# A change to a kernel

A Trainium2 kernel in Tile. Each change is traced through the code before it is run; then its result is given, and at the end why.

## The inputs

From the reference program:

~~~python
D_MODEL = 1024
BATCH = 1
SEQ = 1024
DEPTH = 1
GRID_W = 64
CTX_LEN = 256
NA_HEADS = 8
NA_HEAD_DIM = 64
NA_WIN_H = 8
NA_WIN_W = 16
RET_HEADS = 4
RET_QK_DIM = 128
RET_V_DIM = 256
RET_CHUNK = 128
D_FF = int(math.ceil(8 * D_MODEL / 3 / 128)) * 128
CONV_W = 3
ROPE_BASE = 10000.0
EPS = 1e-6
NA_W = NA_HEADS * NA_HEAD_DIM
RET_QK_W = RET_HEADS * RET_QK_DIM
RET_V_W = RET_HEADS * RET_V_DIM
IN_SPLITS = [NA_W, NA_W, NA_W, RET_QK_W, RET_QK_W, RET_V_W, RET_V_W, D_MODEL, D_MODEL]
IN_COLS = sum(IN_SPLITS)
IN_OFFSETS = [int(o) for o in np.cumsum(IN_SPLITS)[:-1]]
kernel_name = "hybrid_natten_retention_convffn_dit"
_drawn_inputs = setup_inputs
def setup_inputs(seed: int = 0) -> dict:
    key = jax.random.key(seed)
    ks = jax.random.split(key, 20)
    def nrm(k, shape, s):
        return jax.random.normal(k, shape, jnp.float32) * s
    base_decay = jnp.asarray(np.log(1.0 - 2.0 ** (-5.0 - np.arange(RET_HEADS))), jnp.float32)
    return {
        "x": nrm(ks[0], (BATCH, SEQ, D_MODEL), 1.0),
        "c": nrm(ks[1], (BATCH, D_MODEL), 1.0),
        "ctx": nrm(ks[2], (BATCH, CTX_LEN, D_MODEL), 1.0),
        "c_ctx": nrm(ks[3], (D_MODEL,), 1.0),
        "w_ada": nrm(ks[4], (DEPTH, D_MODEL, 6 * D_MODEL), 0.5 * D_MODEL ** -0.5),
        "b_ada": nrm(ks[5], (DEPTH, 6 * D_MODEL), 0.01),
        "norm1_g": 1.0 + nrm(ks[6], (DEPTH, D_MODEL), 0.01),
        "w_in": nrm(ks[7], (DEPTH, D_MODEL, IN_COLS), D_MODEL ** -0.5),
        "na_rpb": nrm(ks[8], (DEPTH, NA_HEADS, 2 * NA_WIN_H - 1, 2 * NA_WIN_W - 1), 0.1),
        "ret_log_decay_fwd": base_decay[None] * (1.0 + nrm(ks[9], (DEPTH, RET_HEADS), 0.05)),
        "ret_log_decay_bwd": base_decay[None] * (1.0 + nrm(ks[10], (DEPTH, RET_HEADS), 0.05)),
        "w_proj_na": nrm(ks[11], (DEPTH, NA_W, D_MODEL), NA_W ** -0.5),
        "w_proj_ret": nrm(ks[12], (DEPTH, RET_V_W, D_MODEL), RET_V_W ** -0.5),
        "w_out": nrm(ks[13], (DEPTH, D_MODEL, D_MODEL), D_MODEL ** -0.5),
        "norm2_g": 1.0 + nrm(ks[14], (DEPTH, D_MODEL), 0.01),
        "w_up": nrm(ks[15], (DEPTH, D_MODEL, 2 * D_FF), D_MODEL ** -0.5),
        "conv_w": nrm(ks[16], (DEPTH, CONV_W, 2 * D_FF), CONV_W ** -0.5),
        "conv_b": nrm(ks[17], (DEPTH, 2 * D_FF), 0.01),
        "w_down": nrm(ks[18], (DEPTH, D_FF, D_MODEL), D_FF ** -0.5),
        "final_norm_g": 1.0 + nrm(ks[19], (D_MODEL,), 0.01),
    }
def setup_inputs(seed=0):
    import zlib
    import numpy as np
    out = dict(_drawn_inputs(seed))
    spreads = {}
    factors = {'b_ada': 5.403,
     'norm1_g': 8.0,
     'na_rpb': 8.0,
     'norm2_g': 8.0,
     'conv_b': 8.0,
     'final_norm_g': 5.673}
    for name, (base, spread) in spreads.items():
        noise = np.random.default_rng([zlib.crc32(name.encode()), seed]).standard_normal(out[name].shape)
        drawn = base * np.exp(spread * noise) if base else spread * noise
        out[name] = __import__('jax').numpy.asarray(drawn.astype(out[name].dtype))
    for name, factor in factors.items():
        out[name] = (out[name] * factor).astype(out[name].dtype)
    return out
~~~

## The kernel

This version passes the check below. Parts that the changes do not touch are left out, as marked.

~~~python
from contextlib import nullcontext
import concourse.bass as bass
import concourse.tile as tile
from concourse import mybir
from concourse._compat import with_exitstack
from concourse.masks import make_identity
F32 = mybir.dt.float32
F32R = mybir.dt.float32r
AF = mybir.ActivationFunctionType
ALU = mybir.AluOpType
AX = mybir.AxisListType
PSUM = bass.MemoryType.PSUM
DRAM = bass.MemoryType.DRAM
P = 128
D = 1024
KB = D // P
T = 1024
NTB = T // P
C = 256
NCB = C // P
GW = 64
GR = T // GW
NJ = 8
NA_HEADS = 8
HD = 64
NPAIR = NA_HEADS // 2
RH = 4
DV = 256
FF = 2816
NF = FF // P
# ... lines 31 to 35 left out
def tile_hybrid_layer(ctx, tc: tile.TileContext, io, dbg=None):
    nc = tc.nc
    vec, act, pool, pe, sync = nc.vector, nc.scalar, nc.gpsimd, nc.tensor, nc.sync
    def sb(name, side, bufs=1):
        return tc.alloc_tile_pool(name=name, bufs=bufs, side=side, reuse_waits="tile")
    def ps(name, side, bufs=1):
        return tc.alloc_tile_pool(name=name, bufs=bufs, side=side, space=PSUM, reuse_waits="tile")
    dram = tc.alloc_tile_pool(name="dram", bufs=1, space=DRAM)
    d_ona = dram.tile([GR, NJ, 8, NPAIR * P], F32, name="d_ona")
# ... lines 45 to 47 left out
    d_gate = dram.tile([2 * KB, 2, P, 512], F32, name="d_gate")
    d_pn = dram.tile([KB, 2, P, 512], F32, name="d_pn")
# ... lines 50 to 53 left out
    d_w = dram.tile([NF // 2, 4, P, 512], F32, name="d_w")
# ... lines 55 to 62 left out
    ident = cpool.tile([P, P], F32, name="ident")
# ... lines 64 to 67 left out
    wpool = sb("wstream", "left")
    def split(hi, lo, src, lo_eng=None):
        act.copy(hi, src)
        (lo_eng or vec).tensor_tensor(lo, src, hi.bitcast(F32), ALU.subtract)
    def rawload(src, pin=lambda ins: ins):
        raw = wpool.tile([P, 512], F32, tag="raw", bufs=3, name="raw")
        pin(sync.dma_start(raw, src))
        return raw
    def wtile():
        return wpool.tile([P, 2, 512], F32R, tag="wc", bufs=6, name="wc")
    def wload(src, lo_eng=None, into=None):
        raw = rawload(src)
        wc = into if into is not None else wtile()
        split(wc[:, 0], wc[:, 1], raw, lo_eng)
        return wc
# ... lines 83 to 94 left out
    def mm_a(out, wcs, hi, lo):
        for _ in chain(out, wcs, hi, lo):
            pass
# ... lines 98 to 103 left out
    hxpool = sb("hx", "left")
# ... lines 105 to 121 left out
    def s_tile(tag, bufs, n=D):
# ... lines 123 to 134 left out
    def low(grid, half, kb, dt):
        p, n = (hxpool, 512) if grid else (hcpool, C)
        return p.tile([P, n], dt, tag=f"low{half}{kb}", name="low")
    for kb in (*range(KB // 2, KB), *range(KB // 2)):
        for half in range(2):
            hx[0][kb, half] = hxpool.tile([P, 512], F32R, tag=f"high{half}{kb}", name="hx0")
            xT[True, kb, half] = low(True, half, kb, F32)
    for kb in range(KB):
        xT[False, kb, 0] = low(False, 0, kb, F32)
    def p_tile(tag):
        return p0.tile([P, 512], F32, tag=tag, bufs=2 if tag == "tp" else 3, name=tag)
# ... lines 146 to 149 left out
        grid, half, i = tb < NTB, tb // 4 % 2 if tb < NTB else 0, tb % 4 if tb < NTB else tb - NTB
        for n, kb in enumerate(kbs):
# ... lines 152 to 154 left out
    copy = {"act": act.copy, "vec": vec.tensor_copy}
# ... lines 156 to 162 left out
        return x if (grid, half, kb) in moved else tps[grid, half, kb][:, : x.shape[-1]]
# ... lines 164 to 167 left out
        act.activation(h, turned(grid, half, kb), AF.Identity, bias=sh, scale=a)
    def mod_v(grid, half, kb, v=None):
# ... lines 170 to 193 left out
            arow[g] = p_tile("tp")
# ... lines 195 to 201 left out
        acolT[g] = p_tile("tp")
# ... lines 203 to 210 left out
        for kb in (2 * g, 2 * g + 1):
# ... lines 212 to 257 left out
    def mm_tile():
        return pmm.tile([P, 512], F32, tag="mm", bufs=2, name="mm")
    gate_list = [(db, br) for db in range(KB) for br in range(2)]
    spilled = {}
# ... lines 262 to 266 left out
    def gate_fill(p, tag, bufs, g, wg):
        db, br = g
        for half in range(2):
            m = mm_tile()
            yield from chain(m, wg, hxs(0, half), hxs(1, half), STEP)
            t = p.tile([P, 512], F32, tag=tag, bufs=bufs, name="gs")
            act.copy(t, m)
            sync.dma_start(d_gate[db * 2 + br, half], t)
            if half:
                spilled[g] = True
            yield
# ... lines 278 to 280 left out
    NK = T + C
# ... lines 282 to 288 left out
    def place_lows():
        for i in range(2):
            kls.append([na.tile([P, NK], F32R, name=f"kL{i}{h}") for h in range(2)])
# ... lines 292 to 350 left out
    class Unit:
# ... lines 352 to 358 left out
        def scores(self):
            j, nl, nt, k0, pair = self.j, self.nl, self.nt, self.g0 * P, self.pair
# ... lines 361 to 364 left out
            self.Pm = Pm = [na.tile([P, 640], F32, tag="P", bufs=2, name="P") for _ in range(2)]
# ... lines 366 to 409 left out
        def output(self):
# ... lines 411 to 418 left out
            pr = self.pair.pr
# ... lines 420 to 425 left out
    late = tc.keep_in_program_order
    def ada_col2(i):
        w = ada2[i]
        late(vec.scalar_tensor_tensor(w, w, 1.0, cs2[0], ALU.mult, ALU.mult, accum_out=col[:, 16 + i : 17 + i]))
# ... lines 430 to 459 left out
    nraw, nxt = {}, {}
# ... lines 461 to 463 left out
        nxt[i] = place if i else wtile()
# ... lines 465 to 476 left out
    def ctx_mm(t):
        m = mt[0, t, 2] = mm_tile()
        mm_a(m[:, :C], first[t], hcs(0), hcs(1))
    ch = {}
    with tc.manual_schedule():
# ... lines 482 to 788 left out
        s0.release()
        na = sb("na", "right")
        for shape, dt, tag, bufs in (
# ... lines 792 to 794 left out
            ([P, NJ + NCB, 2, 2, HD], F32R, "V", 1),
# ... lines 796 to 799 left out
        ):
            na.tile(shape, dt, tag=tag, bufs=bufs, name=tag)
        place = na.tile([P, NJ + NCB, 2, 2, HD], F32R, tag="V", bufs=1, name="place").rearrange("p g h i d -> p (g h i d)")
        place = place[:, 0:1024].rearrange("p (i n) -> p i n", i=2)
        place_lows()
        pairs.append(Pair(0))
# ... lines 806 to 825 left out
        p0.release()
        pmm = ps("mm_ps", "left")
        pna = ps("na_ps", "right")
        pairs.append(Pair(1))
# ... lines 830 to 846 left out
        ev_lo(1, 2, 0)
        ev_hi(2, 2, 0)
    bcol, gcol = cst["b"], cst["g"]
    lg = cst["lg"]
    pairs[0].load_bias()
    gates = []
    def prefetch(pr, t):
        if pr < NPAIR:
            blocks[pr, t] = load_block(pr, t)
        elif len(fill) < NA_FILL:
            gates.append(gate_load())
    def filler():
        for pr in range(1, NPAIR):
            if pr > 1:
                pairs.append(Pair(pr))
            for t in range(3):
                for half in (0, 1, 2) if t else (0, 1) if pr > 1 else ():
                    yield from pairs[pr].proj({t: blocks[pr, t]}, t, half)
                prefetch(pr + 1, t)
        while gates:
            g = gates.pop(0)
            yield from gate_fill(na, "gs", 1, *g)
            prefetch(NPAIR, 0)
    pieces = filler()
    for t in (1, 2):
# ... lines 872 to 877 stand in the diff
        u1 = us[i - 1] if 1 <= i <= NPAIR * NJ else None
        u2 = us[i - 2] if i >= 2 else None
        if i == 0:
# ... lines 881 to 886 stand in the diff
            u1.transp(0)
        piece()
        if u1:
            u1.transp(1)
        if live:
            pair = pairs[i // NJ]
            if i % NJ == 0 and i:
                pair.load_bias()
            us.append(Unit(pair, i % NJ))
            us[i].scores()
        if u2:
# ... lines 898 to 910 stand in the diff
    cosT = rc.tile([P, NTB + 1, 2, 32], F32, name="rope")
    sync.dma_start(cosT, io["rope"])
    Dm = rc.tile([P, RH, P], F32, name="Dm")
    def decay_masks():
        dtab = rt.tile([P, 4, P], F32, tag="dtab", bufs=1, name="dtab")
        sync.dma_start(dtab, io["dtab"])
        for h in range(RH):
            f, b = lg[:, 0, h : h + 1], lg[:, 1, h : h + 1]
            e1 = rt.tile([P, P], F32, tag="A0", bufs=1, name="e1")
            act.activation(e1, dtab[:, 0], AF.Exp, scale=f)
            act.activation(Dm[:, h], dtab[:, 1], AF.Exp, scale=b)
            vec.scalar_tensor_tensor(e1, e1, RKS, dtab[:, 2], ALU.mult, ALU.mult)
            vec.scalar_tensor_tensor(Dm[:, h], Dm[:, h], RKS, dtab[:, 3], ALU.mult, ALU.mult)
            vec.tensor_tensor(Dm[:, h], Dm[:, h], e1, ALU.add)
    class Head:
        def __init__(self, h):
            self.h = h
            fwd = h % 2 == 0
            self.order = list(range(NTB)) if fwd else list(range(NTB - 1, -1, -1))
            self.back = self.order[::-1]
            self.ci = 0 if fwd else 1
            self.oi = 1 - self.ci
            self.wr = []
            for kb in range(KB):
                t = rt.tile([P, 2, 512], F32R, tag="wx", bufs=2, name="wx") if kb >= 6 else None
                self.wr.append(wload(io["w_ret"][h, kb], into=t))
            self.init = [rt.tile([P, DV], F32, tag=f"init{i}", bufs=2, name=f"init{i}") for i in range(2)]
# ... lines 938 to 943 left out
        def front(self, i):
            src, tb = (hcp, i) if i < NCB else (hxp, self.order[i - NCB])
            c0 = P if i < NCB else 0
            m = mm_tile()
            for kb in range(KB):
# ... lines 949 to 951 left out
                if kb in (2, 5):
                    yield
            vtag = f"c{i}" if i < NCB else tb
            self.v[i] = v = rt.tile([P, 2, DV], F32R, tag=f"v{vtag}", bufs=1, name="v")
            act.copy(v[:, 0], m[:, 256:512])
            vec.tensor_tensor(v[:, 1], m[:, 256:512], v[:, 0].bitcast(F32), ALU.subtract)
            r0 = rt.tile([P, 2, 2, 2, 32], F32, tag="r0", bufs=2, name="r0")
            self.r0[i] = r0f = r0.rearrange("p q a t i -> p q (a t i)")
            if i < NCB:
                act.copy(r0f[:, 1], m[:, P : 2 * P])
                return
            r1 = rt.tile([P, 2, 2, 2, 32], F32, tag="r1", bufs=2, name="r1")
            mv = m[:, 0:256].rearrange("p (q a t i) -> p q a t i", q=2, a=2, t=2)
            for a, ti in ((0, tb), (1, NTB)):
# ... lines 966 to 971 left out
        def turn(self, i):
            if i < NCB:
                return
            tb = self.order[i - NCB]
            tp = prt.tile([P, 2, P], F32, tag="s", bufs=2, name="tp")
            for q in range(2):
                pe.transpose(tp[:, q], self.r0[i][:, q], ident)
            self.qk[tb] = qkt = rt.tile([P, 2, 2, P], F32R, tag=f"qk{tb}", bufs=1, name="qk")
            act.copy(qkt[:, 0], tp)
            vec.tensor_tensor(qkt[:, 1], tp, qkt[:, 0].bitcast(F32), ALU.subtract)
        def state(self, i):
            k, v = self.r0[i][:, 1], self.v[i]
            kz = rt.tile([P, 2, 2, P], F32R, tag="kz", bufs=2, name="kz")
            dS = prt.tile([P, 2, DV], F32, tag="w", bufs=2, name="dS")
            need = {NCB: (self.ci,), NCB + NTB - 1: (self.oi,)}.get(i, (0, 1))
            for d in need:
                act.activation(kz[:, d, 0], k, AF.Copy, scale=self.dec(d))
                vec.scalar_tensor_tensor(kz[:, d, 1], k, self.dec(d), kz[:, d, 0].bitcast(F32), ALU.mult, ALU.subtract)
            for d in need:
                mm3(dS[:, d], kz[:, d, 0], kz[:, d, 1], v[:, 0], v[:, 1], True, True)
# ... lines 992 to 1000 left out
            n = i - NCB
            tb = self.order[n]
            if n + 1 < NTB:
                nx = self.order[n + 1]
                s = rt.tile([P, DV], F32, tag=f"st{nx}", bufs=1, name="st")
                vec.scalar_tensor_tensor(s, self.sts[tb], self.dec(4 + self.ci), dS[:, self.ci], ALU.mult, ALU.add)
                self.sts[nx] = s
            if n > 0:
                d = rt.tile([P, DV], F32, tag=f"ds{tb}", bufs=1, name="ds")
                act.copy(d, dS[:, self.oi])
                self.dss[tb] = d
        def mix_a(self, n):
# ... lines 1013 to 1015 left out
            SS = rt.tile([P, 2, 2, DV], F32R, tag="SS", bufs=1, name="SS")
            for i, s in ((self.ci, self.sts[tb]), (self.oi, run)):
                act.copy(SS[:, 0, i], s)
                pool.tensor_tensor(SS[:, 1, i], s, SS[:, 0, i].bitcast(F32), ALU.subtract)
            if n + 1 < NTB:
                self.run = rt.tile([P, DV], F32, tag="run", bufs=2, name="run")
# ... lines 1022 to 1024 left out
            A0 = rt.tile([P, P], F32, tag="A0", bufs=1, name="A0")
            self.A[n] = A = rt.tile([P, 2, P], F32R, tag="Ahl", bufs=2, name="A")
            vec.tensor_tensor(A0, Ap, Dm[:, self.h], ALU.mult)
            split(A[:, 0], A[:, 1], A0)
# ... lines 1029 to 1031 left out
            self.o[n] = o = rt.tile([P, DV], F32, tag="o", bufs=3, name="o")
            act.activation(o, Q[:, 0], AF.Copy, scale=self.dec(2))
            vec.scalar_tensor_tensor(o, Q[:, 1], self.dec(3), o, ALU.mult, ALU.add)
        def mix_b(self, n):
            A, v, o = self.A[n], self.v[self.order.index(self.back[n]) + NCB], self.o[n]
# ... lines 1037 to 1039 left out
            bs = rt.tile([P, 6], F32, tag="bs", bufs=2, name="bs")
            mvr = rt.tile([P, 4], F32, tag="mvr", bufs=2, name="mvr")
# ... lines 1042 to 1045 left out
            vec.tensor_scalar(o, o, mvr[:, 0:1], mvr[:, 3:4], ALU.subtract, ALU.mult)
        def mix_c(self, n):
            tb, o = self.back[n], self.o[n]
            tp = prt.tile([P, 2, P], F32, tag="s", bufs=2, name="tpo")
            for b in range(2):
                pe.transpose(tp[:, b], o[:, b * P : (b + 1) * P], ident)
            h = self.h
            end = h == RH - 1 and n >= NTB - 2
            if end:
                ot = wpool.tile([P, 512], F32, tag="raw", bufs=3, name="oe")[:, : 2 * P].rearrange("p (b t) -> p b t", b=2)
            else:
                ot = rt.tile([P, 2, P], F32, tag="ot", bufs=2, name="ot")
            act.copy(ot, tp)
            stores.append((d_oret[2 * h : 2 * h + 2, :, tb * P : (tb + 1) * P].rearrange("b p t -> p b t"), ot))
            if not end:
                sync.dma_start(*stores.pop())
    stores = []
    class Mix:
        def __init__(self, head):
            self.head, self.n = head, 0
        def a(self):
            if self.n < NTB:
                self.head.mix_a(self.n)
        def b(self):
            if 0 <= self.n - 1 < NTB:
                self.head.mix_b(self.n - 1)
        def c(self):
            if 0 <= self.n - 2 < NTB:
# ... lines 1074 to 1101 stand in the diff
        step()
        if mix:
            mix.a()
            mix.b()
        step()
        if head:
            head.turn(i)
        if mix:
            mix.c()
        step()
        for _ in main:
# ... lines 1113 to 1120 stand in the diff
    for h in range(RH):
        head = Head(h)
        for i in range(NCB + NTB):
            slot(head.front(i), mix, *last)
            if i == 0:
                mix = Mix(last[0]) if h else None
            last = (head, i)
# ... lines 1128 to 1136 stand in the diff
        for _ in range(n):
            next(it, None)
            yield
    slot(pieces_of(tl, 2), mix, *last)
# ... lines 1141 to 1149 stand in the diff
    hcpool.release()
    rr = sb("gate_raws", "right")
    tg = sb("hx_sums", "right")
    onap = sb("onap", "right")
    ap_ = sb("ada2", "right")
    pg = ps("gate_ps", "right")
    KH = KB // 2
    def g_ps(name):
        return pg.tile([P, 512], F32, tag="g", bufs=6, name=name)
# ... lines 1159 to 1166 stand in the diff
            kb, c0 = k + KH * i, half * 512
            b[i, half] = t = g_raw("b")
            late(pool.tensor_tensor(t, hxp(0, kb, c0, 512).bitcast(F32), hxp(1, kb, c0, 512).bitcast(F32), ALU.add))
        b11, b12, b21, b22 = b[0, 0], b[0, 1], b[1, 0], b[1, 1]
        for c, o, x, y in (("T1", b11, b12, b11), ("T3", b12, b22, b12), ("T2", b22, b22, b11), ("T4", b21, b21, b22)):
            late(vec.tensor_tensor(o, x, y, ALU.subtract))
        yield
        for c, src in (("T2", b22), ("T1", b11), ("T3", b12), ("T4", b21)):
# ... lines 1175 to 1193 stand in the diff
    def with_vec(ins):
        prev = next(i for i in reversed(nc.cur_bb.bb.instructions) if i.engine == mybir.EngineType.DVE)
        tc.add_manual_dep(ins.ins, prev.name, mybir.DependencyInfo(mybir.DependencyClass.Sync, mybir.DependencyReason.DATA))
    class Seven:
        loaded = False
        def load(self, pin=lambda ins: ins):
            self.loaded = True
            self.a21, self.a22, self.a11, self.a12 = [self.raw(self.src[b, i]) for b, i in ((1, 0), (1, 1), (0, 0), (0, 1))]
            self.s1, self.s2, self.s3, self.s4 = (self.raw(None) for _ in range(4))
            pin(pool.tensor_tensor(self.s1, self.a21, self.a22, ALU.add))
            pool.tensor_tensor(self.s2, self.s1, self.a11, ALU.subtract)
            pool.tensor_tensor(self.s3, self.a11, self.a21, ALU.subtract)
            pool.tensor_tensor(self.s4, self.a12, self.s2, ALU.subtract)
        def fetch(self, b, half):
            pass
        def prod(self, bank, a, c, first, last):
            w = wtile()
            split(w[:, 0], w[:, 1], a)
            for k, (xh, xl) in enumerate(self.moving(c)):
                open3(bank, w[:, 0, k * P : (k + 1) * P], w[:, 1, k * P : (k + 1) * P], xh, xl, first and k == 0, last and k == KH - 1)
        def add(self, b, half, bank, x):
            vec.tensor_tensor(self.dst(b, half), bank, x, ALU.add)
            self.done(b, half)
        def step(self, n):
            if n == 0:
                if not self.loaded:
                    self.load()
                self.banks()
                self.p1, self.u2, self.u3 = (self.tmp() for _ in range(3))
                self.prod(self.X, self.a11, "B11", True, False)
                act.copy(self.p1, self.X)
# ... lines 1225 to 1246 left out
    HALVES = {"B11": (0, 0), "B21": (KH, 0), "B22": (KH, 1)}
    def interleaved(n0, n):
        return [(i, k) for _, i, k in sorted((7 * i + 2 * k, i, k) for i in range(n0, n) for k in range(7))]
    class Gates(Seven):
        def __init__(self, kind, n):
            self.kind, self.n = kind, n
            w = io["w_rg" if kind == "ret" else "w_gate"]
            self.src = {(b, i): w[n, b, i] for b in range(2) for i in range(2)}
            self.c = {}
        def raw(self, src):
            t = g_raw("wr")
            if src is not None:
                sync.dma_start(t, src)
            return t
        def tmp(self):
            return gr.tile([P, 512], F32, tag="p", bufs=6, name="pu")
        def banks(self):
            self.X, self.Y, self.Z = (g_ps("u") for _ in range(3))
        def moving(self, c):
            if c[0] == "T":
                return [(hxT[c][0][:, k], hxT[c][1][:, k]) for k in range(KH)]
            k0, half = HALVES[c]
            return [(hxp(0, k0 + k, half * 512, 512), hxp(1, k0 + k, half * 512, 512)) for k in range(KH)]
        def dst(self, b, half):
            self.c[b, half] = gr.tile([P, 512], F32, tag="c", bufs=5, name="c")
            return self.c[b, half]
        def c11(self):
            self.done(0, 0, self.dst(0, 0), self.X)
        def fetch(self, b, half):
            if self.kind == "ret" or b == 0:
                self.o = gr.tile([P, 512], F32, tag="o", bufs=2, name="o")
                sync.dma_start(self.o, d_oret[2 * self.n + b, :, half * 512 : half * 512 + 512] if self.kind == "ret" else d_pn[self.n, half])
        def done(self, b, half, t=None, src=None):
            t = self.c[b, half]
            src, n, cs = t if src is None else src, self.n, slice(half * 512, half * 512 + 512)
            act.activation(t, src, AF.Silu if self.kind == "ret" else AF.Sigmoid)
            if self.kind == "ret" or b == 0:
                vec.tensor_tensor(t, t, self.o, ALU.mult)
# ... lines 1285 to 1310 stand in the diff
    a2 = cpool.tile([P, KB], F32, name="a2")
    pool.tensor_scalar(a2, col[:, 32:40], 1.0, None, ALU.add)
    pool.tensor_tensor(a2, a2, gcol[:, 1], ALU.mult)
    tpa = g_ps("tpa")
    pe.transpose(tpa[:32, :P], col[:, 16:48], ident)
    arow = ap_.tile([32, P], F32, name="arow")
    act.copy(arow, tpa[:32, :P])
# ... lines 1318 to 1344 stand in the diff
    gpool = [sb(f"gates{i}", "right") for i in range(2)]
    def gtile(half, dt, name):
        return gpool[half].tile([P, 512], dt, tag="g", bufs=2 * KB + 1, name=name)
    sg = {}
    def merge_load(db, halves=(0, 1)):
        for half in halves:
            sg[db, 0, half] = gtile(half, F32, "sg")
            sync.dma_start(sg[db, 0, half], d_pn[db, half])
            sg[db, 1, half] = t = gtile(half, F32, "sg")
            sync.dma_start(t, d_gate[2 * db + 1, half])
            if (db, 1) in spilled:
                act.activation(t, t, AF.Sigmoid)
    wop = sb("wout", "right")
    gate1 = wop.tile([P, D], F32, name="gate1")
# ... lines 1359 to 1393 stand in the diff
        wo[kb, 0] = wload(io["w_out"][0, kb], into=t)
    hxpool.release()
    pg.release()
    pmm.release()
    h2p = sb("h2", "left")
    h2 = [[h2p.tile([P, 2, 512], F32R, tag="h2", bufs=KB, name="h2a") for _ in range(KB)], None]
    op = sb("outp", "right")
    po = ps("out_ps", "left")
    pu = [ps("u_ps0", "right")]
    for kb in (6, 7, 0, 1, 2, 3, 4, 5):
        t = (wop if kb >= 6 else op).tile([P, 2, 512], F32R, tag="wx", bufs=2, name="wx") if kb >= 4 else None
        wo[kb, 1] = wload(io["w_out"][1, kb], into=t)
    def out_proj(tb):
        half, ts = tb // 4, slice((tb % 4) * P, (tb % 4 + 1) * P)
        x1 = op.tile([P, D], F32, tag="x1", bufs=3, name="x1")
        xr = op.tile([P, D], F32, tag="xn", bufs=2, name="xn")
        sync.dma_start(x1, io["x"][tb * P : (tb + 1) * P])
        for dh in range(2):
            cs = slice(dh * 512, dh * 512 + 512)
            m = po.tile([P, 512], F32, tag="o", bufs=2, name="om")
            for kb in range(KB):
                wc = wo[kb, dh]
                h_, l_ = mg[kb, half]
                mm3(m, h_[:, ts], l_[:, ts], wc[:, 0], wc[:, 1], kb == 0, kb == KB - 1)
            vec.tensor_tensor(xr[:, cs], m, gate1[:, cs], ALU.mult)
            vec.tensor_tensor(x1[:, cs], xr[:, cs], x1[:, cs], ALU.add)
        sync.dma_start(d_x1[tb * P : (tb + 1) * P], x1)
        ss = op.tile([P, 2], F32, tag="ss", bufs=2, name="ss")
        act.activation(xr, x1, AF.Square, accum_out=ss[:, 0:1])
        vec.tensor_scalar(ss[:, 0:1], ss[:, 0:1], 1.0 / D, EPS, ALU.mult, ALU.add)
        pool.tensor_tensor(ss[:, 1:2], ss[:, 0:1], mhalf[:, 0:1], ALU.pow)
        vec.tensor_scalar(xr, x1, ss[:, 1:2], None, ALU.mult)
        return xr
    def norm_out(tb, xr):
        half, ts = tb // 4, slice((tb % 4) * P, (tb % 4 + 1) * P)
        if tb == 4:
            h2[1] = [(gtile(0, F32R, "h2h"), gtile(0, F32R, "h2l")) for _ in range(KB)]
# ... lines 1431 to 1434 left out
        for kg in range(2):
            tp = po.tile([P, 4, P], F32, tag="t", bufs=2, name="tp2")
            for k in range(4):
                pe.transpose(tp[:, k], xr[:, (kg * 4 + k) * P : (kg * 4 + k + 1) * P], ident)
            for k in range(4):
                kb = kg * 4 + k
                t = h2[half][kb]
                h_, l_ = (t[:, 0, ts], t[:, 1, ts]) if half == 0 else (t[0][:, ts], t[1][:, ts])
                a, sh = a2[:, kb : kb + 1], col[:, 24 + kb : 25 + kb]
                act.activation(h_, tp[:, k], AF.Identity, bias=sh, scale=a)
                v = vr[:, kb]
                vec.tensor_scalar(v, tp[:, k], a, sh, ALU.mult, ALU.add)
                vec.tensor_tensor(l_, v, h_.bitcast(F32), ALU.subtract)
# ... lines 1448 to 1451 left out
        vec.tensor_tensor(b11, b12, b11, ALU.subtract)
        vec.tensor_tensor(b12, b22, b12, ALU.subtract)
        vec.tensor_tensor(b22, b22, b11, ALU.subtract)
        vec.tensor_tensor(b21, b21, b22, ALU.subtract)
        for c, t in enumerate((b11, b22, b12, b21)):
            sync.dma_start(d_t[c, tb - 4], t)
    xr = None
    for tb in range(NTB):
        nx = out_proj(tb)
        if tb:
            norm_out(tb - 1, xr)
        xr = nx
    def up(u, wu, half):
        h = h2[half]
        hi, lo = ([t[:, i] for t in h] if half == 0 else [t[i] for t in h] for i in range(2))
        mm_a(u[:, half * 512 : half * 512 + 512], wu, lambda k: hi[k], lambda k: lo[k])
    def up_load(j, br):
        return [wload(io["w_up"][j, br, i]) for i in range(2)]
    def u_tile(n):
        return pu[n // 2 % 2].tile([P, T], F32, tag="u", bufs=2, name="u")
    early = []
    for br in range(2):
        early.append((u_tile(br), up_load(0, br)))
        up(*early[br], 0)
    norm_out(NTB - 1, xr)
    po.release()
    pu.append(ps("u_ps1", "left"))
    op.release()
    wop.release()
    gpool[1].release()
    rp = sb("raws", "right")
    tpl = sb("combs", "right")
    tap = sb("conv", "right")
    cw = tap.tile([P, 2 * NF, 3], F32, name="cw")
    sync.dma_start(cw, io["conv_w"])
    cb = tap.tile([P, 2 * NF], F32, name="cb")
    sync.dma_start(cb, io["conv_b"])
# ... lines 1489 to 1505 left out
    def conv(j, gate, value):
        at = tap.tile([P, T], F32, tag="act", bufs=3, name="at")
        ta = tap.tile([P, T], F32, tag="ta", bufs=1, name="ta")
        for br, u, dst in ((0, gate, ta), (1, value, at)):
            blk = br * NF + j
            act.activation(dst, u, AF.Identity, bias=cb[:, blk : blk + 1], scale=cw[:, blk, 1:2])
            vec.scalar_tensor_tensor(dst[:, 1:T], u[:, 0 : T - 1], cw[:, blk, 0:1], dst[:, 1:T], ALU.mult, ALU.add)
            vec.scalar_tensor_tensor(dst[:, 0 : T - 1], u[:, 1:T], cw[:, blk, 2:3], dst[:, 0 : T - 1], ALU.mult, ALU.add)
# ... lines 1514 to 1516 left out
        if j < NH:
            sync.dma_start(d_a[A11, j], acts[j][0])
            return
        j -= NH
        (a11, a21), (a12, a22) = acts[j], acts[j + NH]
# ... lines 1522 to 1524 left out
        for c, x, y, o in ((S1, a21, a22, ALU.add), (S2, S1, a11, ALU.subtract), (S3, a11, a21, ALU.subtract), (S4, a12, S2, ALU.subtract)):
            x, y = (prev[v] if isinstance(v, int) else v for v in (x, y))
            prev[c] = wpool.tile([P, 512], F32, tag="raw", bufs=3, name="sa")
            pool.tensor_tensor(prev[c], x, y, o)
            sync.dma_start(d_a[c, j], prev[c])
    def u_out():
        return tap.tile([P, T], F32, tag="uu", bufs=4, name="uu")
    def comb(c):
        t = [tpl.tile([P, 4, KH, P], F32R, name=f"T{c}{i}") for i in range(2)]
        for b in range(4):
            if b % 2 == 0:
                pair = u_out()
            raw = pair[:, b % 2 * 512 : b % 2 * 512 + 512]
            sync.dma_start(raw, d_t[c, b])
            split(t[0][:, b], t[1][:, b], raw.rearrange("p (k t) -> p k t", k=KH))
        return t
    combs = {}
    class Up(Seven):
        def __init__(self, n, j):
            self.n, self.j = n, j
            self.src = {(b, i): io["w_up"][j, b, i] for b in range(2) for i in range(2)}
        def raw(self, src):
            return ur_load(src) if src is not None else rp.tile([P, 512], F32, tag="r", bufs=12, name="s")
        def tmp(self):
            return gtile(0, F32, "pu")
        def banks(self):
# ... lines 1551 to 1553 left out
            self.u = [u_out() for _ in range(2)]
        def moving(self, c):
            if c[0] == "T":
                h_, l_ = combs[c]
                return [(h_[:, :, k], l_[:, :, k]) for k in range(KH)]
            k0, half = HALVES[c]
            return [(t[:, 0], t[:, 1]) if half == 0 else t for t in h2[half][k0 : k0 + KH]]
        def dst(self, b, half):
            return self.u[b][:, half * 512 : half * 512 + 512]
        def c11(self):
            act.copy(self.dst(0, 0), self.X)
# ... lines 1565 to 1568 left out
    def down_source(j, c):
        x, n = c[0], int(c[1:])
        if x == "T":
            return d_w[j, n - 1]
        if x == "B":
            return io["w_down"][n % 10 - 1, NH * (n // 10 - 1) + j]
        return d_a[{"A11": A11, "A12": A12, "A22": A22, "S1": S1, "S2": S2, "S3": S3, "S4": S4}[c], j]
    seq = [j + NH * i for j in range(NH) for i in range(2)]
    PLAIN = 2
    units = [Up(n, j) for n, j in enumerate(seq)]
    units[PLAIN].load(with_vec)
    for n, j in enumerate(seq[:PLAIN]):
        us2 = []
        for br in range(2):
# ... lines 1583 to 1585 left out
            us2.append(u)
        for c in ((1, 0), (2, 3))[n]:
            combs[f"T{c + 1}"] = comb(c)
        conv(j, *us2)
    units[PLAIN + 1].load()
    for i, n in interleaved(PLAIN, NF):
        units[i].step(n)
    pu[1].release()
    pu[0].release()
    tap.release()
    tpl.release()
    dp = sb("down", "right")
    pd = [ps(f"d_ps{i}", ("right", "left")[i]) for i in range(2)]
    fg = dp.tile([P, D], F32, name="fg")
    sync.dma_start(fg, io["final_g"].to_broadcast([P, D]))
    gate2 = brow(3, dp.tile([P, D], F32, name="gate2"))
    ssf = dp.tile([P, NTB, 5], F32, name="ssf")
    QB = NTB // 2
    NL = 4
    def dw_tile(tag, bufs):
        return dp.tile([P, 512], F32, tag=tag, bufs=bufs, name=tag)
    def operands(p, j):
        a, w = h2p.tile([P, 2, 512], F32R, tag="h2", bufs=KB, name="ahl"), wtile()
        for t, c in zip((a, w), DOWN[p]):
            split(t[:, 0], t[:, 1], stream.get((j, c)))
# ... lines 1611 to 1615 left out
    def gs(dh):
        return slice(dh * 512, dh * 512 + 512)
    banks = [[pd[g].tile([P, 512], F32, tag="y", bufs=4, name="y") for _ in range(QB)] for g in range(2)]
    def steps(p, js, first, last):
        g = p % 2
        for j in js:
            a, w = operands(p, j)
            for b in range(QB):
                ts = slice(b * P, (b + 1) * P)
                open3(banks[g][b], a[:, 0, ts], a[:, 1, ts], w[:, 0], w[:, 1], first and j == 0, last and j == NH - 1)
# ... lines 1626 to 1628 left out
    def early_part(tb, dh):
        s, z = ssf[:, tb], part[tb, dh]
        pool.tensor_scalar(s[:, 2:3], s[:, dh : dh + 1], 1.0 / D, EPS, ALU.mult, ALU.add)
        pool.tensor_tensor(z, z, fg[:, gs(dh)], ALU.mult)
    def finish(tb, dh):
        s, ts = ssf[:, tb], slice(tb * P, (tb + 1) * P)
        pool.tensor_scalar(s[:, 3:4], s[:, dh : dh + 1], 1.0 / D, s[:, 2:3], ALU.mult, ALU.add)
# ... lines 1636 to 1639 left out
        sync.dma_start(io["out"][ts, gs(1 - dh)], z0)
        sync.dma_start(io["out"][ts, gs(dh)], z1)
    stream = Stream([(j, c) for p in DOWN for j in range(NH) for c in p], 8)
    p1, u2, u3 = ([gtile(0, F32, "pd") for _ in range(QB)] for _ in range(3))
    steps(0, range(NH), True, False)
    for b in range(QB):
        act.copy(p1[b], banks[0][b])
    steps(1, range(NH), True, False)
    for b in range(QB):
        vec.tensor_tensor(u2[b], banks[1][b], p1[b], ALU.add)
    steps(2, range(NH), False, True)
    for b in range(QB):
        x, z = rows_of(b, 0), dw_tile("x2", NTB)
# ... lines 1653 to 1657 left out
    steps(3, range(NH), False, False)
# ... lines 1659 to 1663 left out
    steps(4, range(NH), True, False)
    for b in range(QB):
        x, z = rows_of(QB + b, 1), dw_tile("x2", NTB)
# ... lines 1667 to 1672 left out
    steps(5, range(NH), False, True)
# ... lines 1674 to 1682 left out
    steps(6, range(NH - NL), False, False)
    tl = [operands(6, j) for j in range(NH - NL, NH)]
    with tc.manual_schedule():
        for b in range(QB):
            ts = slice(b * P, (b + 1) * P)
            for i, (a, w) in enumerate(tl):
                open3(banks[0][b], a[:, 0, ts], a[:, 1, ts], w[:, 0], w[:, 1], False, i == NL - 1)
# ... lines 1690 to 1697 left out
    pd[1].release()
    pd[0].release()
    dp.release()
    rp.release()
    gpool[0].release()
    h2p.release()
    wpool.release()
    edge.release()
    cpool.release()
    dram.release()
def layout(inputs):
# ... lines 1709 to 1712 left out
    cols = lambda v: v.reshape(-1, P).T
# ... lines 1714 to 1720 left out
    out["w_ada1"] = ac(w_ada[:, :2048].T.reshape(2, KB, P, D).transpose(1, 0, 2, 3)[2 * NPE :])
    out["w_ada2"] = ac(w_ada[:, 2048:].T.reshape(32, P, D))
# ... lines 1723 to 1729 left out
    out["w_qkv"] = ac(np.stack([np.stack([stat(blk(o + p * P)) for o in (0, o_k, o_v)]) for p in range(NPAIR)]))
    out["w_ret"] = ac(
        np.stack(
            [
                np.concatenate([blk(o_rq + h * P), blk(o_rk + h * P), w_in[:, o_rv + h * DV : o_rv + (h + 1) * DV]], 1).reshape(KB, P, 512)
                for h in range(RH)
# ... lines 1736 to 1738 left out
    out["w_rg"] = ac(np.stack([np.stack([stat(blk(o_rg + h * DV + b * P)) for b in range(2)]) for h in range(RH)]))
    out["w_gate"] = ac(np.stack([np.stack([stat(blk(o + d * P)) for o in (o_ga, o_gb)]) for d in range(KB)]))
    pn, prt = g["w_proj_na"][0], g["w_proj_ret"][0]
    out["w_pna"] = ac(np.stack([stat(pn[:, d * P : (d + 1) * P]) for d in range(KB)]))
    out["w_pret"] = ac(np.stack([stat(prt[:, d * P : (d + 1) * P]) for d in range(KB)]))
    out["w_out"] = ac(g["w_out"][0].reshape(KB, P, 2, 512).transpose(2, 0, 1, 3))
    wu = g["w_up"][0]
    out["w_up"] = ac(np.stack([np.stack([stat(wu[:, b * FF + j * P : b * FF + (j + 1) * P]) for b in range(2)]) for j in range(NF)]))
    out["w_down"] = ac(g["w_down"][0].reshape(NF, P, 2, 512).transpose(2, 0, 1, 3))
    out["conv_w"] = ac(g["conv_w"][0].reshape(3, 2 * NF, P).transpose(2, 1, 0))
    out["conv_b"] = ac(g["conv_b"][0].reshape(2 * NF, P).T)
# ... lines 1750 to 1755 left out
    for j, gs in ((0, (0, 1)), (1, (0, 1, 2)), (NJ - 1, (NJ - 2, NJ - 1))):
        qc = j * 8 + np.arange(8)
        c0 = np.clip(qc - 8, 0, GW - 16)
        for gk in gs:
# ... lines 1760 to 1766 left out
            idx.append(i.reshape(P, P))
    out["na_bias"] = ac(flat[:, np.concatenate(idx, 1)])
    lgs = np.stack([g["ret_log_decay_fwd"][0], g["ret_log_decay_bwd"][0]])
    out["lg"] = ac(np.broadcast_to(lgs[None], (P, 2, RH)))
# ... lines 1771 to 1775 left out
    tok = np.arange(T).reshape(NTB, P)
# ... lines 1777 to 1780 left out
def build(nc, arrays):
    io = {k: nc.dram_tensor(f"in_{k}", a.shape, mybir.dt.from_np(a.dtype), kind="ExternalInput").ap() for k, a in arrays.items()}
    io["out"] = nc.dram_tensor("out_0_dram", (T, D), F32, kind="ExternalOutput").ap()
    with tile.TileContext(nc) as tc:
        tile_hybrid_layer(tc, io)
def kernel(**inputs):
    import concourse.bacc as _bacc
    from concourse.bass_utils import run_bass_kernel_spmd as _run
# ... lines 1789 to 1792 left out
    return r.results[0]["out_0_dram"].reshape(1, T, D)
~~~

## The check

Each version is built for the chip and then run in the instruction-level simulator with its race detector on. The run must end, and the outputs must be finite and agree with the reference within bounds. A version can fail by a data race, a semaphore race, a deadlock, NaN or inf, wrong values, a read of memory that it has not written, or a refusal by the build. The simulator fills memory that was never written with NaN and refuses most reads of bytes that still belong to an earlier tile. Tile gives a tile its slot at its first write; tiles of one tag take their slots in the order in which the code first writes them, while other ready work may be reordered; a deadlock over slots is found when the kernel is built.

## Change 1, to the kernel above

~~~diff
--- before.py
+++ after.py
@@ -872,6 +872,34 @@
         prefetch(1, t)
     def piece():
         next(pieces, None)
+    NH = NF // 2
+    def down_sums():
+        def load(j, n):
+            t = na.tile([P, 512], F32, tag="pj", bufs=3, name="pj")
+            sync.dma_start(t, io["w_down"][n % 2, NH * (n // 2) + j])
+            return t
+        def minus(o, x, y):
+            late(pool.tensor_tensor(o, x, y, ALU.subtract))
+        store = None
+        for j in range(NH):
+            b0, b1 = load(j, 0), load(j, 1)
+            yield
+            b3 = load(j, 3)
+            minus(b0, b1, b0)
+            yield
+            sync.dma_start(d_w[j, 0], b0)
+            minus(b1, b3, b1)
+            yield
+            sync.dma_start(d_w[j, 2], b1)
+            minus(b3, b3, b0)
+            yield
+            sync.dma_start(d_w[j, 1], b3)
+            b2 = load(j, 2)
+            yield
+            minus(b2, b2, b3)
+            yield
+            sync.dma_start(d_w[j, 3], b2)
+    sums = down_sums()
     us = []
     for i in range(NPAIR * NJ + 2):
         live = i < NPAIR * NJ
@@ -881,6 +909,7 @@
             ada_load()
         for n in (0, 1) if i == 1 else (i,) if 1 < i < 32 else ():
             ada_col2(n)
+        next(sums, None)
         if u1:
             if u1.j == 0:
                 u1.pair.values()
@@ -898,13 +927,24 @@
             u2.output()
         if u1:
             u1.values()
+        next(sums, None)
         piece()
         piece()
-    for _ in pieces:
-        pass
+    for it in (pieces, sums):
+        for _ in it:
+            pass
     pna.release()
     na.release()
     csp.release()
+    onl = sb("ona0", "left")
+    d_onat = d_ona.rearrange("r j c d -> (r j c) d")
+    ona = [[onl.tile([P, NPAIR, 512], F32R, name=f"ona0{w}") for w in range(2)], None]
+    def ona_turn(n, raw, tp):
+        for k in range(NPAIR):
+            pe.transpose(tp[:, k], raw[:, k * P : (k + 1) * P], ident)
+        dst = [t[:, :, n % 4 * P : (n % 4 + 1) * P] for t in ona[n // 4]]
+        act.copy(dst[0], tp)
+        vec.tensor_tensor(dst[1], tp, dst[0].bitcast(F32), ALU.subtract)
     rc = sb("retc", "right")
     rt = sb("ret", "right")
     prt = ps("ret_ps", "right")
@@ -1074,28 +1114,6 @@
                 self.head.mix_c(self.n - 2)
         def done(self):
             return self.n >= NTB + 2
-    NH = NF // 2
-    def down_sums(pool_, j0, j1, bufs=8):
-        def load(j, n):
-            t = pool_.tile([P, 512], F32, tag="pj", bufs=bufs, name="pj")
-            sync.dma_start(t, io["w_down"][n % 2, NH * (n // 2) + j])
-            return t
-        ts, store = [load(j0, n) for n in range(4)], None
-        yield
-        for j in range(j0, j1):
-            nxt = []
-            for n, (c, x, y, o) in enumerate(((1, 1, 0, 0), (3, 3, 1, 1), (2, 3, 0, 3), (4, 2, 3, 2))):
-                late(pool.tensor_tensor(ts[o], ts[x], ts[y], ALU.subtract))
-                if store:
-                    sync.dma_start(*store)
-                store = (d_w[j, c - 1], ts[o])
-                if j + 1 < j1:
-                    nxt.append(load(j + 1, n))
-                yield
-            ts = nxt
-        sync.dma_start(*store)
-    RET_SUMS, GATE_SUMS = 5, 9
-    ret_sums = down_sums(rt, 0, RET_SUMS)
     def slot(main, mix, head=None, i=None):
         def step():
             next(main, None)
@@ -1113,8 +1131,6 @@
             pass
         if head:
             head.state(i)
-            if i < NCB + NTB - 3 and (head.h == 0 or i >= NCB):
-                next(ret_sums, None)
         if mix:
             mix.n += 1
     mix, last = None, (None, None)
@@ -1128,9 +1144,14 @@
             if h == 0 and i == NCB:
                 decay_masks()
     def tail():
+        n = 0
         for _ in range(RET_FILL):
             g = gate_load()
-            yield from gate_fill(rt, "kz", 2, *g)
+            for _ in gate_fill(rt, "kz", 2, *g):
+                yield
+                if n % 4 == 1 and n // 4 < 4:
+                    ona_turn(n // 4, rawload(d_onat[n // 4 * P : (n // 4 + 1) * P]), mm_tile().rearrange("p (k t) -> p k t", k=NPAIR))
+                n += 1
     STEP = 2
     tl = tail()
     def pieces_of(it, n):
@@ -1141,9 +1162,8 @@
     mix = Mix(head)
     while not mix.done():
         slot(pieces_of(tl, 2 if mix.n < NTB else 3), mix)
-    for it in (tl, ret_sums):
-        for _ in it:
-            pass
+    for _ in tl:
+        pass
     prt.release()
     rt.release()
     rc.release()
@@ -1159,8 +1179,7 @@
     def g_raw(name):
         return rr.tile([P, 512], F32, tag="r", bufs=10, name=name)
     hxT = {c: [tg.tile([P, KH, 512], F32R, name=f"hx{c}{i}") for i in range(2)] for c in ("T2", "T1", "T3", "T4")}
-    ona = [onap.tile([P, NPAIR, T], F32R, name=f"ona{i}") for i in range(2)]
-    d_onat = d_ona.rearrange("r j c d -> (r j c) d")
+    ona[1] = [onap.tile([P, NPAIR, 512], F32R, name=f"ona1{w}") for w in range(2)]
     def hx_sums(k):
         b = {}
         for i, half in ((0, 1), (0, 0), (1, 1), (1, 0)):
@@ -1175,19 +1194,12 @@
             split(hxT[c][0][:, k], hxT[c][1][:, k], src)
         yield
     onr = []
-    for n in range(KB):
+    for n in range(4, NTB):
         raw = g_raw("onr")
         sync.dma_start(raw, d_onat[n * P : (n + 1) * P])
         onr.append(raw)
     while stores:
         sync.dma_start(*stores.pop(0))
-    for n, raw in enumerate(onr):
-        tp = pg.tile([P, NPAIR, P], F32, tag="g", bufs=6, name="tpn")
-        for k in range(NPAIR):
-            pe.transpose(tp[:, k], raw[:, k * P : (k + 1) * P], ident)
-        dst = [ona[w][:, :, n * P : (n + 1) * P] for w in range(2)]
-        act.copy(dst[0], tp)
-        vec.tensor_tensor(dst[1], tp, dst[0].bitcast(F32), ALU.subtract)
     def open3(out, ah, al, bh, bl, first, last):
         for n, (a, b) in enumerate(((ah, bh), (ah, bl), (al, bh))):
             pe.matmul(out, a, b, start=first and n == 0, stop=last and n == 2, skip_group_check=True)
@@ -1285,26 +1297,28 @@
             sync.dma_start(d_orr[2 * n + b, :, cs] if self.kind == "ret" else d_pn[n, half] if b == 0 else d_gate[2 * n + 1, half], t)
     nsp = len(spilled) // 2
     gu = [Gates("ret", h) for h in range(RH)] + [Gates("merge", db) for db in range(nsp, KB)]
-    hs = None
-    for db in range(KB):
-        if db % 2 == 0:
-            hs = hx_sums(db // 2)
+    hs, wp = None, {}
+    for n, (db, half) in enumerate(((0, 0), (1, 0), (0, 1), (1, 1), *((db, half) for db in range(2, KB) for half in range(2)))):
+        if n % 4 == 0:
+            hs = hx_sums(n // 4)
             next(hs)
-        wp = [wload(io["w_pna"][db, 0])]
-        for half in range(2):
-            sl_ = slice(half * 512, half * 512 + 512)
-            m = g_ps("pn")
-            mm_a(m, wp, lambda k: ona[0][:, k, sl_], lambda k: ona[1][:, k, sl_])
-            t = onap.tile([P, 512], F32, tag="pn", bufs=3, name="pnt")
-            if (db, 0) in spilled:
-                g = onap.tile([P, 512], F32, tag="sg", bufs=2, name="sgt")
-                sync.dma_start(g, d_gate[2 * db, half])
-                act.activation(g, g, AF.Sigmoid)
-                vec.tensor_tensor(t, m, g, ALU.mult)
-            else:
-                act.copy(t, m)
-            sync.dma_start(d_pn[db, half], t)
-        if db % 2 == 0:
+        if db not in wp:
+            wp[db] = [wload(io["w_pna"][db, 0])]
+        m = g_ps("pn")
+        mm_a(m, wp[db], lambda k: ona[half][0][:, k], lambda k: ona[half][1][:, k])
+        if n == 0:
+            for i, raw in enumerate(onr):
+                ona_turn(4 + i, raw, pg.tile([P, NPAIR, P], F32, tag="g", bufs=6, name="tpn"))
+        t = onap.tile([P, 512], F32, tag="pn", bufs=3, name="pnt")
+        if (db, 0) in spilled:
+            g = onap.tile([P, 512], F32, tag="sg", bufs=2, name="sgt")
+            sync.dma_start(g, d_gate[2 * db, half])
+            act.activation(g, g, AF.Sigmoid)
+            vec.tensor_tensor(t, m, g, ALU.mult)
+        else:
+            act.copy(t, m)
+        sync.dma_start(d_pn[db, half], t)
+        if n % 4 == 2:
             next(hs)
     gu[0].load()
     pool.tensor_tensor(col[:, 16:48], col[:, 16:48], bcol[:, 16:48], ALU.add)
@@ -1318,27 +1332,31 @@
     sync.dma_start(d_ada, arow)
     ap_.release()
     onap.release()
+    onl.release()
     gr = sb("gates", "right")
+    orl = sb("orr", "left")
     orr = {}
+    PLACES = {(0, 0): (1, 0), (1, 0): (0, 0), (1, 1): (0, KH)}
     def orr_raw(half, k):
-        i, kb = (k // KH if half else 1 - k // KH), k % KH + KH * half
-        orr[half, k] = [hxpool.tile([P, 512], F32R, tag=f"{t}{i}{kb}", bufs=1, name="orr") for t in ("high", "low")]
+        if (half, k // KH) in PLACES:
+            i, k0 = PLACES[half, k // KH]
+            orr[half, k] = [hxpool.tile([P, 512], F32R, tag=f"{t}{i}{k0 + k % KH}", bufs=1, name="orr") for t in ("high", "low")]
+        else:
+            orr[half, k] = [orl.tile([P, 512], F32R, name="orr") for _ in range(2)]
         return orr[half, k], rawload(d_orr[k, :, half * 512 : half * 512 + 512], late)
-    gate_sums = down_sums(gr, RET_SUMS, GATE_SUMS)
     steps = interleaved(0, len(gu))
-    n0, fetched = steps.index((len(gu) - 1, 0)), None
+    n0, fetched = steps.index((len(gu) - 1, 0)) - 6, None
+    fetches = [(0, k) for k in range(2 * RH)] + [(1, k) for k in range(KH)]
+    wp_next = []
     for n, (i, k) in enumerate(steps):
         gu[i].step(k)
-        if n % 3 == 1:
-            next(gate_sums, None)
         if fetched:
             split(*fetched[0], fetched[1])
             fetched = None
-        if n0 <= n < n0 + 2 * RH:
-            fetched = orr_raw(0, n - n0)
-    wp0 = [wload(io["w_pret"][0, i]) for i in range(2)]
-    for _ in gate_sums:
-        pass
+        if 0 <= n - n0 < len(fetches):
+            fetched = orr_raw(*fetches[n - n0])
+        if n >= len(steps) - 3 and len(wp_next) < 2:
+            wp_next.append(wload(io["w_pret"][0, len(wp_next)]))
     gr.release()
     tg.release()
     rr.release()
@@ -1359,35 +1377,29 @@
     def brow(i, t):
         sync.dma_start(t, d_ada[8 * i : 8 * i + 8].rearrange("a b -> (a b)").unsqueeze(0).to_broadcast([P, D]))
         return t
-    pjp = sb("out_sums", "right")
-    out_sums = down_sums(pjp, GATE_SUMS, NH, 7)
     mg = {}
-    wp_next = wp0
-    for db in range(KB):
-        wp = wp_next
-        if db == 0:
-            merge_load(0, (0,))
-            for k in range(2 * RH):
-                hl, raw = orr_raw(1, k)
-                split(*hl, raw)
-            merge_load(0, (1,))
-        if db + 1 < KB:
-            wp_next = [wload(io["w_pret"][db + 1, i]) for i in range(2)]
-            merge_load(db + 1)
-        if db == 2:
+    wps = {0: wp_next}
+    merge_load(0, (0,))
+    for k in range(KH, 2 * RH):
+        hl, raw = orr_raw(1, k)
+        split(*hl, raw)
+    merge_load(0, (1,))
+    for n, (db, half) in enumerate(((0, 0), (1, 0), (0, 1), (1, 1), *((db, half) for db in range(2, KB) for half in range(2)))):
+        nx = 1 if n == 0 else db + 1
+        if nx < KB and nx not in wps:
+            wps[nx] = [wload(io["w_pret"][nx, i]) for i in range(2)]
+            merge_load(nx)
+        if n == 4:
             brow(0, gate1)
-        for half in range(2):
-            m = g_ps("pr")
-            mm_a(m, wp, lambda k: orr[half, k][0], lambda k: orr[half, k][1])
-            g = sg[db, 1, half]
-            vec.tensor_tensor(g, m, g, ALU.mult)
-            (vec if db == KB - 1 else pool).tensor_tensor(g, g, sg[db, 0, half], ALU.add)
-            h_, l_ = gtile(half, F32R, "mh"), gtile(half, F32R, "ml")
-            split(h_, l_, g)
-            mg[db, half] = (h_, l_)
-            if db > 1:
-                next(out_sums, None)
-    pjp.release()
+        m = g_ps("pr")
+        mm_a(m, wps[db], lambda k: orr[half, k][0], lambda k: orr[half, k][1])
+        g = sg[db, 1, half]
+        vec.tensor_tensor(g, m, g, ALU.mult)
+        (vec if db == KB - 1 else pool).tensor_tensor(g, g, sg[db, 0, half], ALU.add)
+        h_, l_ = gtile(half, F32R, "mh"), gtile(half, F32R, "ml")
+        split(h_, l_, g)
+        mg[db, half] = (h_, l_)
+    orl.release()
     wo = {}
     for kb in range(KB):
         t = wop.tile([P, 2, 512], F32R, tag="wo", bufs=KB, name="wo")
~~~

### Trace

1. The diff, in its order.
   - NA loop: `down_sums()` now uses `na` tag `pj`, bufs 3, `[P,512]` F32 (2 KiB a slot). It writes `d_w[j,0..3]` and is advanced twice per `i`.
   - After `csp.release()`: left pool `onl` with `ona00`, `ona01` (`[P,4,512]`, 8 KiB each), and `ona_turn`.
   - The old `down_sums(pool_,...)`, with its calls in `slot`, the gate loop and the merge loop, goes.
   - `tail`: four `ona_turn` calls, using tag `raw` and PSUM tag `mm` (2 banks).
   - Gate phase: `ona[1]` in `onap`, four `onr` loads, and a reordered (db, half) loop over `d_pn`.
   - `orl` left pool, `PLACES`, 12 prefetches, and a reordered merge loop with `wps`.

2. `down_sums` arithmetic. Old: ts0=b1-b0 to index 0, ts1=b3-b1 to index 2, ts3=b3-ts0 to index 1, ts2=b2-ts3 to index 3. The new calls `minus(b0,b1,b0)`, `minus(b1,b3,b1)`, `minus(b3,b3,b0)`, `minus(b2,b2,b3)` go to 0, 2, 1, 3. Values and indices agree. j runs 0..10, and the source index `11*(n//2)+j` reaches 21, inside NF=22.

3. `pj` slots. b0, b1, b3 take three. b2 is first written after `minus(b3,b3,b0)` and the store of b0, both earlier in the code, so it can take b0's slot. Next trip b0' takes b1's, whose store was issued earlier, and b1' takes b3's, whose last reader `minus(b2,b2,b3)` precedes it. No cycle. Five yields times 11 is 55, against 68 calls, and the drain loop comes before `na.release()`. All `minus` operands are SBUF, legal on Pool. Three slots add 6 KiB to `na`; its total cannot be formed because its tag list is partly left out.

4. `onl` on the left. Could it block a release? `hcpool.release()` comes while `onl` is alive. The side on which `hcpool` lies is left out, so this stays unsettled. `onl.release()` precedes `orl`, and `orl.release()` precedes `hxpool.release()`, which nests.

5. Space in the retention phase: 8 slots of `pj` (16 KiB) leave `rt` and 16 KiB of `onl` arrive. In the gate phase `onap` loses 16 KiB of `ona` against the 16 KiB in `onl`. Later `gr` loses its 8 `pj` slots while `orl` arrives. Growth is nil if `orl` holds eight tiles of 2 KiB.

6. `tail` turns. `n%4==1 and n//4<4` fires at n=1, 5, 9, 13. `gate_fill` has an open `m` in one `mm` bank, and `mm_tile()` gives the other; two banks suffice, since `act.copy` and the subtract close the transposed tile before a third is needed. Transposes into the other bank leave the open group's bits alone, because the Trainium skill's PSUM page confines the clear to one bank × quadrant. `RET_FILL` and the yields of `chain` are left out; 14 yields are needed for `ona[0]` to be whole, and roughly two per slot over ten or more slots suggests they exist.

7. Raw slots in `tail`. The two `oe` tiles held in `stores` appear at mix_c n=6, 7, that is mix.n=8, 9. The 14th yield falls near the seventh slot, before them. `d_onat` rows are read long after the NA outputs were stored, through the same tracked DRAM tile.

8. Gate-phase loop. n=0..15. `hx_sums(n//4)` starts at 0, 4, 8, 12 and is advanced again at 2, 6, 10, 14, which matches its two yields. `r` tag: 4 `onr` plus 4 `b` is 8 of 10. `ona[1]` is written at n=0 and first read at n=2 (half 1). Closed by `for i, raw in enumerate(onr)`.

9. `PLACES`. (0,0) goes to high/low of half 1, kb 0..3, which `HALVES` does not use directly. (1,0) goes to half 0, kb 0..3, which is B11. It is fetched at offsets 8..11, while the last unit's step 0, which holds the printed `prod(... "B11" ...)`, is at offset 6. (1,1) goes to half 0, kb 4..7, filled after the loop. After (last,0) nine steps remain, so 16 offsets are available for 12 fetches plus one for the last split.

10. The remaining case is half 0, k=4..7: `orr[half, k] = [orl.tile([P, 512], F32R, name="orr") for _ in range(2)]`. Eight tiles come from `orl = sb("orr", "left")`, so bufs=1, with no tag and one name. Do they have eight slots? Tiles with no tag take the name as tag, and tiles of one tag with no `bufs=` of their own share the pool's `bufs`: one slot here. The removed code always gave `tag=f"{t}{i}{kb}"`, and the other printed untagged tiles made in a loop carry distinct names (`f"kL{i}{h}"`, `f"hx{c}{i}"`, `f"ona0{w}"`, `f"ona1{w}"`, `f"T{c}{i}"`).

11. That slot by hand. At offset 4 `orr_raw(0,4)` makes H4 and L4. One step later `split(*fetched[0], fetched[1])` writes H4 with `act.copy`, taking the only slot. The subtract then writes L4, which needs the same slot, so it waits for the release of H4. H4 is released after its last accessor. One accessor is this very subtract, which reads `hi.bitcast(F32)`; another is the merge matmul through `lambda k: orr[half, k][0]`. The subtract cannot start until H4 is free, and H4 is not free until the subtract has run. A cycle, independent of schedule.

12. Merge loop. `wc`: wps[0], wps[1], wps[2] fill 6 slots by n=1; wps[3] at n=4 waits for wps[0], last read at n=2. `g` slots per half: at db=6, 12 held plus two `sg` pairs is 16, then 17 after one release and two allocations, which fits `2*KB+1`. Each `orr` entry is written before its reader: half 1, k 4..7 before the loop.

13. Weighing. The arithmetic, loop orders and other tags close. The one-slot `orr` tag in `orl` gives a certain slot cycle found while the kernel is built. The open points are the side of `hcpool`, `na` space and `RET_FILL`. The cycle depends on an untagged tile taking its tag from its name; if each had a slot of its own, the version would likely pass. The forecast is a deadlock over slots.

Verdict before the run: it deadlocks (chance of passing: 27 in 100).

### Result

The version deadlocked.

~~~text
DeadlockException: Deadlock detected!
Tile orr_10028 (needed by I-10052, InstTensorTensor from kernel.py::71) is waiting for a slot of tag 'orr' (without tag= or offset=, a tile's tag is its name) of pool 'orr' (bufs=1); all of that tag's slots are held by orr_10027.
Tile raw_10126 (needed by I-10127, InstDMACopy from kernel.py::74) is waiting for a slot of tag 'raw' (without tag= or offset=, a tile's tag is its name) of pool 'wstream' (bufs=3); all of that tag's slots are held by raw_10029, raw_10055, raw_10099.
If the tiles on a line above must be live at the same time, raise bufs= for their tag or give some of them another tag.
  line 1803, in kernel: build(nc, arrays)
  line 1796, in build: with tile.TileContext(nc) as tc:
~~~

## Trying a fix

Steps 10 and 11 found this. orr_10027 is H4 and orr_10028 is L4, which the subtract I-10052 at line 71 must write; pool 'orr' has bufs=1. The 'raw' line, with raw_10029, raw_10055 and raw_10099 holding its 3 slots, follows from those stalled splits. A repair needs eight slots, one for each tile.

~~~diff
--- before.py
+++ after.py
@@ -1343,5 +1343,5 @@
             orr[half, k] = [hxpool.tile([P, 512], F32R, tag=f"{t}{i}{k0 + k % KH}", bufs=1, name="orr") for t in ("high", "low")]
         else:
-            orr[half, k] = [orl.tile([P, 512], F32R, name="orr") for _ in range(2)]
+            orr[half, k] = [orl.tile([P, 512], F32R, tag=f"{t}{k}", bufs=1, name="orr") for t in ("high", "low")]
         return orr[half, k], rawload(d_orr[k, :, half * 512 : half * 512 + 512], late)
     steps = interleaved(0, len(gu))
~~~

Each of the eight tiles now has a tag of its own, so L4 no longer waits for H4 and the raw tiles drain. The pool grows from 2 KiB to 16 KiB on the left, about what `onl` held before it was released, while `gr` has lost its `pj` slots. A space refusal remains possible, as do a race or a second deadlock that the first one hid, but the other printed tags close by count. Chance of passing: 82 in 100.

The patched version was refused by the build.

~~~text
ValueError: Not enough space for pool "wout" with 44 kb per partition, max_allocated=0 in MemoryType.SB. There was 43.25 kb per partition left
  Pool allocated at kernel.py:40
  line 1803, in kernel: build(nc, arrays)
  line 1797, in build: tile_hybrid_layer(tc, io)
  line 1718, in tile_hybrid_layer: cpool.release()
~~~

### A second try, on top of the first

The first cause stands, but its patch fell short: eight real slots make `orl` 16 KiB, and the build now refuses the space while tracing, before it searches for deadlocks. Pool "wout" asks for 44 kb: `gate1` 4, eight `wo` tiles of 4, and two `wx` tiles of 4. Only 43.25 kb is left while `orl` and `hxpool` are alive, so it is 0.75 kb short. The change removed `out_sums` (7 slots, 14 KiB), which stood beside "wout", and put 16 KiB of `orl` there. A repair must free 0.75 kb in that phase. The two `wx` tiles are first written after `orl.release()` and `hxpool.release()`, for kb 6 and 7 of `wo[kb, 1]`. They can live in `op`, which opens there and already holds the other two `wx` tiles, and which is released just before `wop`.

~~~diff
--- before.py
+++ after.py
@@ -1414,5 +1414,5 @@
     pu = [ps("u_ps0", "right")]
     for kb in (6, 7, 0, 1, 2, 3, 4, 5):
-        t = (wop if kb >= 6 else op).tile([P, 2, 512], F32R, tag="wx", bufs=2, name="wx") if kb >= 4 else None
+        t = op.tile([P, 2, 512], F32R, tag="wx", bufs=4, name="wx") if kb >= 4 else None
         wo[kb, 1] = wload(io["w_out"][1, kb], into=t)
     def out_proj(tb):
~~~

"wout" falls from 44 to 36 kb against 43.25 left. `op` grows by the same 8 kb once `hxpool` is gone, so the later total is unchanged, and the first failing version fitted that total. Four tiles have four slots. They may wait for the last merge reads of the old bytes, but those reads come earlier in the code, so no cycle should arise. The scheduler has not yet judged the first patch; a hidden deadlock or race is the main risk. Chance of passing: 84 in 100.

The patched version passed the check.

The pass confirms that eight tags end the slot wait and that "wout" at 36 kb fits, in the simulator; the patched version was not run on a chip. The patch cures both faults for the check and keeps the whole change. It gives up early room: the `wx` tiles for kb 6 and 7 now lie in `op` and may wait for reads of the bytes that `hxpool` and `orl` held. The second edit was not tested alone.

## Why change 1 failed

A tile made without `tag=` or `offset=` takes its name as its tag, and a tag has as many slots as its `bufs`, here the one that `sb("orr", "left")` gives. The message itself states the first half. The replaced code was safe from this because no two of its `orr` tiles shared a tag, `tag=f"{t}{i}{kb}"`.

The second rule is about space: pools alive together share one partition's bytes, so every slot that cures a deadlock must fit beside them. The old merge phase had room beside "wout" for the 14 KiB of `pjp`, but not for the 16 KiB that `orl` needs.

On a chip. The build stops while the instructions are being ordered, so no program exists and nothing reaches a chip.

The trace in hindsight. The forecast was right, and by the real cause. Steps 10 and 11 decided it.

Step 3 is false where it says "Five yields times 11 is 55". The loop body of `down_sums` has six yields, so 66, against 68 calls; the conclusion survives.

Step 5 adds up nothing for the merge phase, where seven `pj` slots (14 KiB) leave and `orl` brings 16 KiB once it has eight slots. The first try had that gap too: its forecast compared `orl` with `onl` and not with `pjp`, and the build refused it. Step 13's remark that a slot for each tile would likely pass was therefore too hopeful.

The number of tail yields in step 6 (`RET_FILL`), the side of `hcpool` in step 4 and the `na` space in step 3 rested on left-out lines. The message settles the naming doubt of step 13. The pass of the patched version settles those three for the check.

To carry over. When a change moves tiles that must live together into a new pool, count the distinct tags, taking the name where no tag is given, and compare `bufs` with the tiles alive at once. Look first at pairs where writing the second tile reads the first, as in `split`. Then add the slots so counted to the other pools alive in each phase.
